# A change to a kernel

A Trainium2 kernel in raw Bass. Each change is traced through the code before it is run; then its result is given, and at the end why.

## The inputs

From the reference program:

~~~python
D_MODEL = 1024
BATCH = 1
SEQ = 512
DEPTH = 1
N_META = 16
ATTN_HEADS = 4
ATTN_HEAD_DIM = 64
ATTN_VALUE_DIM = 2 * ATTN_HEAD_DIM
ATTN_WIDTH = ATTN_HEADS * ATTN_VALUE_DIM
CONV_WIDTH = D_MODEL - ATTN_WIDTH
CONV_K = 3
MIX_WIDTH = ATTN_WIDTH + CONV_WIDTH
IN_PROJ_WIDTH = 3 * ATTN_WIDTH + 3 * CONV_WIDTH
N_EXPERTS = 16
EC_CAPACITY_FACTOR = 2
D_FF_EXPERT = 2 * D_MODEL
ROPE_THETA = 10000.0
Q_BLOCK = 128
NORM_EPS = 1e-6
DEPTH_2 = 2
CHUNK = 64
N_MEM = 256
N_A_LAYERS = DEPTH_2 // 2
N_B_LAYERS = DEPTH_2 - N_A_LAYERS
EPS = 1e-6
M_HEADS = 4
M_HEAD_DIM = D_MODEL // M_HEADS
M_WIDTH = M_HEADS * M_HEAD_DIM
CONV_W = 4
B_HEADS = 8
QK_NOPE = 128
QK_ROPE = 64
QK_HEAD = QK_NOPE + QK_ROPE
V_HEAD = 128
B_WIDTH = B_HEADS * V_HEAD
Q_LORA = 384
KV_LORA = 256
MEM_HEADS = 4
MEM_HEAD_DIM = 128
MEM_WIDTH = MEM_HEADS * MEM_HEAD_DIM
A_IN = 2 * M_WIDTH + 3 * M_WIDTH + 2 * M_HEADS + 2 * MEM_WIDTH
B_IN = Q_LORA + B_WIDTH + 2 * MEM_WIDTH
A_MIX = M_WIDTH + MEM_WIDTH
def setup_inputs(seed=0):
    out = dict(first_inputs(seed))
    for name, value in second_inputs(seed + 1).items():
        if name != "x":
            out[name + "_2"] = value
    return out
def setup_inputs(seed=0):
    import zlib
    import numpy as np
    out = dict(_drawn_inputs(seed))
    spreads = {}
    factors = {'lambda_q1': 8.0,
     'attn_subln_g': 4.578,
     'ffn_norm_g': 4.658,
     'a_norm_2': 6.581,
     'a_conv_b_2': 64.0,
     'a_ig_bias_2': 200.0,
     'a_h_norm_2': 8.0,
     'b_norm_2': 8.0,
     'b_q_lat_norm_2': 8.0,
     'b_q_gain_2': 8.0,
     'kv_norm_2': 8.0,
     'kv_lat_norm_2': 8.0,
     'k_gain_2': 8.0,
     'mem_norm_2': 8.0,
     'mem_q_gain_2': 8.0,
     'mem_k_gain_2': 8.0}
    for name, (base, spread) in spreads.items():
        noise = np.random.default_rng([zlib.crc32(name.encode()), seed]).standard_normal(out[name].shape)
        drawn = base * np.exp(spread * noise) if base else spread * noise
        out[name] = __import__('jax').numpy.asarray(drawn.astype(out[name].dtype))
    for name, factor in factors.items():
        out[name] = (out[name] * factor).astype(out[name].dtype)
    return out
~~~

## The kernel

This version passes the check below. Parts that the changes do not touch are left out, as marked.

~~~python
from contextlib import ExitStack
import numpy as np
import concourse.bass as bass
from concourse import mybir
F32 = mybir.dt.float32
F32R = mybir.dt.float32r
U32 = mybir.dt.uint32
ALU = mybir.AluOpType
ACT = mybir.ActivationFunctionType
AX = mybir.AxisListType
P = 128
D = 1024
KD = D // P
META = 16
SEQ = 512
L1 = META + SEQ
TILES1 = [(i * P, min(P, L1 - i * P)) for i in range(-(-L1 // P))]
TILES2 = [(i * P, P) for i in range(SEQ // P)]
HALF1 = L1 // 2
EPS = 1e-6
LAM_INIT = 0.2
AH, AV = 4, 128
NE = 16
CAP = 2 * L1 // NE
FF = 2 * D
FH = FF // 2
ROUNDS = -(-CAP // 8)
MEM = 256
MH, MDH = 4, 256
MW = MH * MDH
MEMH, MEMD = 4, 128
BH = 8
NOPE, ROPE = 128, 64
QKH = NOPE + ROPE
QL, KVL = 384, 256
NEG = -1.0e30
SLOT = 2048
NSLOT = 12
NPIECE, NSPLIT = 6, 3
MIXING = ([(5120, 8), (5128, 256), (5384, 256), (5640, 256), (5896, 256)] + [(256 * i, 256) for i in range(12)]
          + [(start + 256 * i, 256) for i in range(4) for start in (4096, 3072)])
TWO_PI = 2.0 * np.pi
PI_A = 6.28125
PI_B = float(np.float32(np.round((TWO_PI - PI_A) * 2 ** 19) / 2 ** 19))
PI_C = float(np.float32(TWO_PI - PI_A - PI_B))
ROUND = 12582912.0
def fixed_tables():
    i = np.arange(P)
    ident = np.eye(P)
    rot = np.zeros((P, P))
    for m in range(P):
        if m % 64 < 32:
            rot[m + 32, m] = -1.0
        else:
            rot[m - 32, m] = 1.0
    upto = (i[:, None] <= i[None, :])
    ones = np.ones((P, P))
    after = (i[:, None] > i[None, :])
    causal = np.where(i[None, :] > i[:, None], NEG, 0.0)
    chunk = np.where(i[None, :] // 64 > i[:, None] // 64, NEG, 0.0)
    freq = (np.float32(10000.0) ** (-np.arange(0, 64, 2, dtype=np.float32) / np.float32(64))).astype(np.float32)
    freqs = np.broadcast_to(freq[None, :], (P, 32))
# ... lines 63 to 69 stand in the diff
    def __init__(self, sem):
        self.sem, self.count = sem, 0
    def on(self, engine):
        def step(ins):
            self.count += 1
            ins.then_inc(self.sem, 1)
            engine.wait_ge(self.sem, self.count)
        return step
class Machine:
    def __init__(self, nc, ctx, dram):
        self.nc, self.ctx, self.dram = nc, ctx, dram
        self.stage, self.stage_sems, self.cooling, self.cleared = 0, [], [], []
        self.ps = ctx.enter_context(nc.psum_tensor("ps", [P, 8, 512], F32))
        self.ring_at = 16640
        self.keep_at = self.ring_at + NSLOT * SLOT * 4
        self.keep_end = self.keep_at
        self.ring = self.at("ring", [P, NSLOT, SLOT], self.ring_at)
        self.low_ring = self.ring_at + 6 * SLOT * 4
        self.pieces = self.at("pieces", [P, NPIECE, SLOT], self.low_ring)
        self.high = self.at("pieces_high", [P, NSPLIT, SLOT], self.ring_at, F32R)
        self.low_part = self.at("pieces_low", [P, NSPLIT, SLOT], self.ring_at + NSPLIT * SLOT * 4, F32R)
        self.gaps = [self.ring_at + 3 * SLOT * 4 * i + 2 * SLOT * 4 for i in range(2)]
        self.masks = self.keep("masks", [P, 7 * P + 32])
        self.ident = self.masks[:, 0:P]
        self.rot = self.masks[:, P:2 * P]
        self.upto = self.masks[:, 2 * P:3 * P]
        self.after = self.masks[:, 3 * P:4 * P]
        self.causal = self.masks[:, 4 * P:5 * P]
        self.chunk = self.masks[:, 5 * P:6 * P]
        self.ones = self.masks[:, 6 * P:7 * P]
        self.freqs = self.masks[:, 7 * P:7 * P + 32]
        self.cols = self.keep("cols", [P, 2, P])
        self.eps = self.keep("eps", [P, 1])
        self.lam = self.keep("lam", [P, 1])
        self.gpe = self.keep("gpe", [P, 2, ROPE])
        self.gate_bias = self.keep("gate_bias", [P, 2 * MH])
        self.arena = self.keep_end
        self.dve_steps = Steps(self.lasting("dve_step"))
        self.act_steps = Steps(self.lasting("act_step"))
        self.pool_steps = Steps(self.lasting("pool_step"))
        self.block_loaded = [self.lasting("block_loaded0"), self.lasting("block_loaded1")]
        self.block_free, self.first_sent = {}, {}
        self.first_loaded = self.lasting("first_loaded")
        self.sent = 0
        self.taken = 0
        self.blocks = []
        self.experts_sent = 0
        self.expert_loaded = [self.lasting(f"expert_loaded{i}") for i in range(NPIECE)]
    def lasting(self, name):
        return self.ctx.enter_context(self.nc.semaphore(name))
    def sem(self, name):
        s = self.nc.alloc_semaphore(name)
        self.stage_sems.append(s)
        return s
    def clear_early(self, sems):
        self.stage_sems = [s for s in self.stage_sems if all(s is not x for x in sems)]
        for s in sems:
            self.nc.gpsimd.sem_clear(s)
# ... lines 128 to 133 left out
        self.cooling, self.cleared, self.stage_sems = self.cleared + self.stage_sems, [], []
        self.stage += 1
    def at(self, name, shape, offset, dt=F32):
        return self.nc.alloc_sbuf_tensor_at(name, shape, dt, offset=offset)
    def keep(self, name, shape, dt=F32):
        t = self.at(name, shape, self.keep_end, dt)
        size = 4 * int(np.prod(shape[1:]))
        self.keep_end += -(-size // 32) * 32
        return t
    def area(self, name, shape, offset, dt=F32):
        assert self.arena + offset + 4 * int(np.prod(shape[1:])) <= 229344, name
        return self.at(name, shape, self.arena + offset, dt)
    def low(self, name, shape, offset):
        assert offset + 4 * int(np.prod(shape[1:])) <= 6 * SLOT * 4
# ... lines 148 to 208 left out
        self.count = self.done = self.place = self.before = None
class SplitGemm:
    def __init__(self, m, name, jobs, slots, banks=8, bank_order=None, bank_waits=None):
# ... lines 212 to 222 left out
        count, n_ready, ring, last_in = {"act": 0, "dve": 0}, 0, 0, {}
        for j, job in enumerate(jobs):
            _, k, cols = self.block(j)
            n_units = self.main_units(j)
            self.first_unit.append(len(self.units))
# ... lines 228 to 233 left out
            for unit in new:
# ... lines 235 to 247 left out
                self.units.append(unit)
# ... lines 249 to 307 left out
    def products(self, pe, after=None, start=0, stop=None):
# ... lines 309 to 362 left out
        ins = self.jobs[unit.job]["take"](None, unit.u, self.psum(unit))
# ... lines 364 to 367 left out
    def split(self, which, engine, after=None, start=0):
# ... lines 369 to 404 left out
class PairGemm(SplitGemm):
# ... lines 406 to 412 left out
    def psum(self, unit):
        pair = self.m.ps[:, 2 * unit.bank:2 * unit.bank + 2, :]
        if self.jobs[unit.job]["kind"] == "features":
            return pair[:, :, 0:HALF1]
        tiles = TILES1[2 * unit.u:2 * unit.u + 2]
        return pair[0:tiles[0][1], 0:len(tiles), 0:256]
    def multiply(self, pe, unit, w, a, first, last):
        psum, u = self.psum(unit), unit.u
        for i, (x, y) in enumerate(((0, 0), (0, 1), (1, 0))):
            for b in range(psum.shape[1]):
                if self.jobs[unit.job]["kind"] == "features":
                    lhs, rhs = w[:, x, u * P:(u + 1) * P], a[:, y, b * HALF1:(b + 1) * HALF1]
# ... lines 425 to 429 left out
class FeatureGemm:
    def __init__(self, m, name, kept, takes, pair, slots):
        self.m, self.kept, self.takes = m, kept, takes
        self.ns, self.n_steps = len(slots), 2 * len(takes)
        self.psum = m.ps[:, pair:pair + 2, 0:HALF1]
# ... lines 435 to 456 left out
    def multiply(self, pe, s):
# ... lines 458 to 462 left out
        for i in range(4):
            k = 4 * a + i
            for n, (x, y) in enumerate(((0, 0), (0, 1), (1, 0))):
                for b in range(2):
                    ins = pe.matmul(self.psum[:, b, :], w[:, x, i, :], self.kept[:, k, y, b * HALF1:(b + 1) * HALF1],
# ... lines 468 to 482 left out
def first_layer_stage(m, tok, hn, qk, v, raw, turns, rot_work, kept, slots, late_slots, mixed, names, at, start_at, scales_at,
                      out_slots, load_early, beside):
    others = len(m.stage_sems)
    nc, ps, dram = m.nc, m.ps, m.dram
    nt = len(TILES1)
    halved = lambda t: t.rearrange("p (a b) -> p a b", a=2)
    scale = 64.0 ** -0.5
    tok_junk = m.area("n1_junk", [P, D], start_at)
    stage = m.area("gain_rows", [P, 2, P], start_at + 4096)
    lq = m.area("lambda_rows", [P, 4, 64], start_at + 5120)
    lw = m.area("lambda_work", [P, 2, 64], start_at + 6144)
    ls = m.area("lambda_sums", [P, 4], start_at + 6656)
    mix_rows = m.area("mix_rows", [KD, P], start_at + 6688)
    mix_cols = m.area("mix_cols", [P, KD], start_at + 7200)
    diagonal = m.area("n1_diagonal", [P, L1], start_at + 7232)
    tok_ss = m.area("n1_ss", [P, 3, nt], start_at + 10272)
    scales = m.area("n1_scales", [P, L1], scales_at)
    n1 = {name: m.sem("n1_" + name) for name in
          "cleared first small mix_turned mix_taken squared root inverse turned evicted diagonal spread spread_taken".split()}
    wide = m.lasting("n1_wide")
    gains_turned, gains_taken = m.sem("gains_turned"), m.sem("gains_taken")
    sums, lambda_exps, lambda_ready = m.sem("lambda_sums_ready"), m.sem("lambda_exps_ready"), m.sem("lambda_ready")
    turns_loaded = m.sem("turns_loaded")
    tokens = [m.sem(f"tokens{t}_loaded") for t in range(nt)]
    came = [32] + [16] * (nt - 1)
    order = (0, 1, 2, 4, 3)
    to, m.col_of, loads = 0, {}, []
    for name, src in names:
        k = src.shape[0]
        if to < P and to + k > P:
            to = P
        m.col_of[name] = to
        loads.append((src, to // P, to % P, k))
        to += k
    assert to <= 2 * P
    n_small = 1 + len(loads)
    def take_qk(n0, scale=1.0):
        return lambda step, u, psum: nc.scalar.activation(halved(qk[:, n0 + u, :]), psum, ACT.Copy, scale=scale)
    def take_raw(n):
        return lambda psum: nc.vector.tensor_tensor(halved(raw[:, n, :]), psum, halved(scales[:]), ALU.mult)
    def take_v(c):
        def f(step, u, psum):
            if c == 0 and u == 0:
                nc.scalar.wait_ge(n1["inverse"], 1)
            for b in range(psum.shape[1]):
                rows, t = psum.shape[0], 2 * u + b
                ins = nc.scalar.activation(v[0:rows, t, 256 * c:256 * (c + 1)], psum[:, b, :], ACT.Copy,
                                           scale=tok_ss[0:rows, 2, t:t + 1])
            return ins
        return f
    takes = [("features", "act", take_qk(2 * i, scale if i < 2 else 1.0)) for i in range(4)]
    takes += [("tokens", "act", take_v(c)) for c in range(2)]
    takes += [("features", "dve", lambda step, u, psum, i=i: take_raw(i + u)(psum)) for i in (0, 4)]
    jobs = [dict(kind=kind, act=hn, engine=engine, take=take, early=True) for kind, engine, take in takes]
    jobs[0]["ready"] = {0: [(n1["evicted"], 2 * nt - 1)], 4: [(n1["evicted"], 2 * nt)]}
    for j, job in enumerate(jobs):
        job["split" if j else "keep"] = lambda k: kept[:, k]
    g = PairGemm(m, "in1", jobs, slots, banks=3)
    late = FeatureGemm(m, "late1", kept, [take_raw(i) for i in (8, 9, 2, 6, 10, 3, 7, 11)], 6, late_slots)
# ... lines 542 to 549 stand in the diff
    e = m.area("da_e", [P, 3, 2, L1], at)
    at += 24 * L1
    st = m.area("da_st", [P, 4, 8], at)
    ss = m.area("da_ss", [P, 3, len(TILES1) * AH], at + 128)
    qz = m.area("da_qz", [P, 3, 2, P], at + 384)
    junk = m.area("da_junk", [P, AV], at + 3456)
    shifted = m.area("da_conv", [P, L1], at + 3968)
    spare = m.low_ring + 64 * L1
    pt = m.at("da_pt", [P, 2, len(TILES1), P], spare)
    o = m.at("da_o", [P, len(TILES1), AH, AV], spare + 8 * len(TILES1) * P)
    s = {name: m.sem("da_" + name) for name in
         "scored maxed q_ready exped weights turned pt_ready summed o_ready squared root scaled o_turned cleared "
         "mixed_taken convolved".split()}
    nu = len(units)
    ready = {AH + c: [(s["convolved"], c + 1)] for c in range(4)}
    ready[AH].append((s["scored"], 2 * nu))
    ready[0] = [(s["mixed_taken"], nt)]
    bank_waits = {i: [(s["exped"], 2 * nu)] for i in range(4)}
    bank_waits.update({i: [(s["pt_ready"], nu)] for i in (4,)})
    bank_waits.update({i: [(s["mixed_taken"], nt)] for i in (5, 6)})
    own = m.stage_sems[others:]
    out = out_gemm(m, "out1", mixed, tok, TILES1, out_slots, ready, [4, 5, 6, 0, 1, 2, 3, 7], banks=7,
                   bank_waits=bank_waits)
    out_on_tensor, out_on_scalar, out_on_vector = beside
    o_bank = lambda t: 5 + t % 3
    rows = lambda u: TILES1[units[u][1]][1]
    pair = lambda i: slice(2 * i, 2 * i + 2)
    with nc.Block() as block:
        @block.sync
        def _(sp):
            x = dram["x"][0]
            sp.dma_start(m.masks[:, 0:P], dram["masks"][:, 0:P]).then_inc(n1["first"], 16)
            sp.dma_start(mix_rows[:], dram["mix_norm_g"][0].rearrange("(k p) -> k p", p=P)).then_inc(n1["first"], 16)
            sp.dma_start(tok[0:META, 0, :], dram["meta_tokens"]).then_inc(tokens[0], 16)
            sp.dma_start(tok[META:P, 0, :], x[0:P - META, :]).then_inc(tokens[0], 16)
            for t in order[1:]:
                t0, n = TILES1[t]
                sp.dma_start(tok[0:n, t, :], x[t0 - META:t0 - META + n, :]).then_inc(tokens[t], 16)
            m.send_blocks(sp, 1)
            sp.wait_ge(n1["cleared"], 1)
            for src, g_, to, k in loads:
                sp.dma_start(stage[to:to + k, g_, :], src).then_inc(n1["small"], 16)
            sp.dma_start(m.masks[:, P:], dram["masks"][:, P:]).then_inc(n1["small"], 16)
            sp.dma_start(turns[:], dram["turns"]).then_inc(turns_loaded, 16)
            m.send_blocks(sp, 18)
            sp.wait_ge(late.used, late.n_steps)
            load_early(sp)
            out.send(sp)
        @block.tensor
        def _(pe):
            def turn_tokens():
                pe.wait_ge(n1["first"], 32)
                pe.transpose(ps[:, 4, 0:KD], mix_rows[:], m.ident[0:KD, 0:KD]).then_inc(n1["mix_turned"], 1)
                u = 0
                for t in order:
                    n = TILES1[t][1]
                    pe.wait_ge(tokens[t], came[t])
                    for half in range(2):
                        if u >= 4:
                            pe.wait_ge(n1["evicted"], u - 3)
                        for k in range(4):
                            f = 4 * half + k
                            ins = pe.transpose(ps[:, u % 4, k * P:k * P + n], tok[0:n, t, f * P:(f + 1) * P],
                                               m.ident[0:n, 0:n])
                        ins.then_inc(n1["turned"], 1)
                        u += 1
            def spread_scales():
                pe.wait_ge(n1["small"], 16 * n_small)
                pe.wait_ge(n1["diagonal"], nt)
                for a in range(2):
                    ins = pe.matmul(ps[:, 6 + a, 0:HALF1], m.ones, diagonal[:, a * HALF1:(a + 1) * HALF1],
                                    start=True, stop=True)
                ins.then_inc(n1["spread"], 1)
            def turn_gains():
                pe.wait_ge(n1["spread_taken"], 3)
# ... lines 625 to 637 stand in the diff
                pe.wait_ge(s["q_ready"], 2 * u + 3)
                if u:
                    pe.wait_ge(s["exped"], 2 * u + i - 1)
                else:
                    pe.wait_ge(g.out["dve"], 2 + i)
                for a in range(2):
                    ins = pe.matmul(ps[0:n, 2 * i + a, 0:HALF1], qz[:, u % 3, i, 0:n],
                                    qk[:, 4 + h, a * HALF1:(a + 1) * HALF1], start=True, stop=True)
                ins.then_inc(s["scored"], 1)
            def turn(u, tiles):
                n = rows(u)
                if 0 in tiles:
                    pe.wait_ge(s["weights"], u + 1)
                    if u == 0:
                        pe.wait_ge(g.out["dve"], 4)
                elif u >= 1:
                    pe.wait_ge(s["o_ready"], u)
                for k in tiles:
                    k0, w = TILES1[k]
                    ins = pe.transpose(ps[0:w, 4 + k // 4, (k % 4) * P:(k % 4) * P + n],
                                       e[0:n, u % 3, 0, k0:k0 + w], m.ident[0:n, 0:n])
                ins.then_inc(s["turned"], 1)
            def values(u):
                h, t = units[u]
                n = TILES1[t][1]
                pe.wait_ge(s["pt_ready"], u + 1)
                for k, (k0, w) in enumerate(TILES1):
                    ins = pe.matmul(ps[0:n, 5, 0:AV], pt[0:w, u % 2, k, 0:n],
                                    v[0:w, k, h * AV:(h + 1) * AV], start=(k == 0), stop=(k == nt - 1))
# ... lines 667 to 676 stand in the diff
                if u in step_of:
                    late.multiply(pe, step_of[u])
                if u < nu:
                    scores(u, 0)
                if u >= 2:
                    turn(u - 2, range(4, 5))
                if u < nu:
                    scores(u, 1)
                if u >= 2:
                    values(u - 2)
            for i in range(len(step_of), late.n_steps):
                late.multiply(pe, i)
            def turn_o(t):
                n = TILES1[t][1]
                pe.wait_ge(s["scaled"], t + 1)
                if t == 0:
                    pe.wait_ge(s["o_ready"], nu)
                    pe.wait_ge(late.took, late.n_steps // 2)
                if t >= 3:
                    pe.wait_ge(s["mixed_taken"], t - 2)
                for h in range(AH):
                    ins = pe.transpose(ps[:, o_bank(t), h * P:h * P + n], o[0:n, t, h, :], m.ident[0:n, 0:n])
                ins.then_inc(s["o_turned"], 1)
            out.products(pe, stop=1)
            for t in range(3):
                turn_o(t)
            out.products(pe, start=1, stop=2)
            for t in range(3, nt):
                turn_o(t)
            out.products(pe, out_on_tensor(pe), start=2)
        @block.scalar
        def _(act):
            def exps(u, i):
                n = rows(u)
                b = u % 3
                act.wait_ge(s["maxed"], 2 * u + i + 1)
                if u >= 3:
                    act.wait_ge(s["turned"], 2 * (u - 2))
                nc.scalar.activation(e[0:n, b, i, :].rearrange("p (a c) -> p a c", a=2),
                                     ps[0:n, pair(i), 0:HALF1], ACT.Exp, bias=st[0:n, u % 4, i:i + 1],
                                     accum_out=st[0:n, u % 4, 2 + i:3 + i]).then_inc(s["exped"], 1)
            def take_turned(u):
                n = rows(u)
                act.wait_ge(s["turned"], 2 * u + 1)
                nc.scalar.activation(pt[:, u % 2, 0:4, 0:n],
                                     ps[:, 4, :].rearrange("p (k c) -> p k c", k=4)[:, :, 0:n], ACT.Copy)
            def take_last_turned(u):
                n, w = rows(u), TILES1[-1][1]
                act.wait_ge(s["turned"], 2 * u + 2)
                nc.scalar.activation(pt[0:w, u % 2, 4, 0:n], ps[0:w, 5, 0:n], ACT.Copy).then_inc(s["pt_ready"], 1)
            def take_values(u):
                h, t = units[u]
                n = TILES1[t][1]
                act.wait_ge(s["summed"], u + 1)
                nc.scalar.activation(o[0:n, t, h, :], ps[0:n, 5, 0:AV], ACT.Copy,
                                     scale=st[0:n, u % 4, 4:5]).then_inc(s["o_ready"], 1)
            def squares():
                act.wait_ge(n1["cleared"], 1)
                nc.scalar.activation(tok_ss[:, 1, 0:1], m.eps[:], ACT.Sqrt)
                for i, t in enumerate(order):
                    n = TILES1[t][1]
                    act.wait_ge(tokens[t], came[t])
                    nc.scalar.activation(tok_junk[0:n, :], tok[0:n, t, :], ACT.Square, scale=D ** -0.5,
                                         accum_out=tok_ss[0:n, 0, t:t + 1]).then_inc(n1["squared"], 1)
                    act.wait_ge(n1["squared"], i + 1)
            def root():
                nc.scalar.activation(tok_ss[:, 1, :], tok_ss[:, 0, :], ACT.Sqrt, bias=m.eps[:, 0:1]).then_inc(n1["root"], 1)
            def exp_lambda():
                act.wait_ge(sums, 2)
                nc.scalar.activation(ls[:, 2:4], ls[:, 0:2], ACT.Exp).then_inc(lambda_exps, 1)
            squares()
            work = {2: [root], 20: [exp_lambda]}
            for i in range(late.ns):
                work.setdefault(n_early - 2 + i, []).append(lambda i=i: late.high_of(act, i))
            g.split("act", act, work)
            for u in range(nu + 2):
                if u >= 2:
                    take_turned(u - 2)
                i = step_of.get(u)
                if u >= 2:
                    take_last_turned(u - 2)
                if u < nu:
                    exps(u, 0)
                if u >= 2:
                    take_values(u - 2)
                if u < nu:
                    exps(u, 1)
                if i is not None and i + late.ns < late.n_steps:
                    late.high_of(act, i + late.ns)
            out.highs(act, 0)
            act.wait_ge(s["squared"], nu)
            nc.scalar.activation(ss[:, 1, :], ss[:, 0, :], ACT.Sqrt, bias=m.eps[:, 0:1]).then_inc(s["root"], 1)
            out.split("act", act, out_on_scalar(act), start=1)
        @block.vector
# ... lines 771 to 782 stand in the diff
                n, b = rows(u), u % 3
                of = lambda c, w=1: st[0:n, u % 4, c:c + w]
                dve.wait_ge(s["exped"], 2 * u + 2)
                step(nc.vector.reciprocal(of(4, 2), of(2, 2)))
                step(nc.vector.scalar_tensor_tensor(out=of(6), in0=of(5), scalar=m.lam[0:n, :], in1=of(2),
                                                    op0=ALU.mult, op1=ALU.mult))
                nc.vector.scalar_tensor_tensor(out=e[0:n, b, 0, :], in0=e[0:n, b, 1, :], scalar=of(6),
                                               in1=e[0:n, b, 0, :], op0=ALU.mult,
                                               op1=ALU.add).then_inc(s["weights"], 1)
            def squares(u):
                h, t = units[u]
                n = TILES1[t][1]
                dve.wait_ge(s["o_ready"], u + 1)
                nc.vector.tensor_tensor_reduce(
                    out=junk[0:n, :], in0=o[0:n, t, h, :], in1=o[0:n, t, h, :], scale=1.0 / AV, scalar=0.0,
                    op0=ALU.mult, op1=ALU.add,
                    accum_out=ss[0:n, 0, t * AH + h:t * AH + h + 1]).then_inc(s["squared"], 1)
                dve.wait_ge(s["squared"], u + 1)
            def maxima(u):
                n = rows(u)
                for i in range(2):
                    dve.wait_ge(s["scored"], 2 * u + i + 1)
                    nc.vector.tensor_reduce(st[0:n, u % 4, i:i + 1], ps[0:n, pair(i), 0:HALF1],
                                            AX.XY, ALU.max, negate=True).then_inc(s["maxed"], 1)
            def take_tokens():
                dve.wait_ge(n1["mix_turned"], 1)
                nc.vector.tensor_copy(mix_cols[:], ps[:, 4, 0:KD]).then_inc(n1["mix_taken"], 1)
                dve.wait_ge(n1["mix_taken"], 1)
                u = 0
                for t in order:
                    t0, n = TILES1[t]
                    for half in range(2):
                        dve.wait_ge(n1["turned"], u + 1)
                        bank = ps[:, u % 4, :].rearrange("p (k c) -> p k c", k=4)[:, :, 0:n]
                        gain = spread(mix_cols[:, 4 * half:4 * half + 4], n)
                        nc.vector.tensor_tensor(hn[:, 4 * half:4 * half + 4, t0:t0 + n], bank, gain,
                                                ALU.mult).then_inc(n1["evicted"], 1)
                        u += 1
            def invert():
                dve.wait_ge(n1["root"], 1)
                nc.vector.reciprocal(tok_ss[:, 2, :], tok_ss[:, 1, :]).then_inc(n1["inverse"], 1)
                dve.wait_ge(n1["inverse"], 1)
                for t, (t0, n) in enumerate(TILES1):
                    nc.vector.tensor_scalar(diagonal[:, t0:t0 + n], m.ident[:, 0:n], tok_ss[:, 2, t:t + 1], None,
                                            ALU.mult).then_inc(n1["diagonal"], 1)
            def take_scales():
                dve.wait_ge(n1["spread"], 1)
                dve.wait_ge(turns_loaded, 16)
                spread_out = ps[:, 6:8, 0:HALF1]
                nc.vector.tensor_copy(halved(scales[:]), spread_out).then_inc(n1["spread_taken"], 1)
                for i in range(2):
                    nc.vector.tensor_tensor(halved(turns[:, i, :]), spread_out, halved(turns[:, i, :]),
                                            ALU.mult).then_inc(n1["spread_taken"], 1)
                dve.wait_ge(n1["spread_taken"], 3)
            def take_gains():
                dve.wait_ge(gains_turned, 1)
                nc.vector.tensor_copy(m.cols[:].rearrange("p a b -> p (a b)"), ps[:, 6, 0:2 * P]).then_inc(gains_taken, 1)
                dve.wait_ge(gains_taken, 1)
                step(nc.vector.tensor_scalar(m.col("subln"), m.col("subln"), 1.0 - LAM_INIT, None, ALU.mult))
# ... lines 842 to 850 left out
                step(nc.vector.tensor_scalar(m.lam[:], m.lam[:], -LAM_INIT, None, ALU.add))
                dve.sem_inc(lambda_ready, 1)
            nc.vector.memset(m.eps[:], EPS)
            nc.vector.memset(tok_ss[:], 1.0)
            nc.vector.memset(ss[:], 1.0).then_inc(s["cleared"], 1)
            nc.vector.memset(stage[:], 0.0).then_inc(n1["cleared"], 1)
            dve.wait_ge(s["cleared"], 1)
            dve.wait_ge(n1["cleared"], 1)
            take_tokens()
            after = {3: [invert], 8: [take_scales], 11: [take_gains], 18: [sum_lambda], 24: [take_lambda]}
            for n in range(8):
                after.setdefault(turn_at[n] + 3, []).append(lambda n=n: turn(n))
            for i in range(late.ns):
                after.setdefault(n_early - 2 + i, []).append(lambda i=i: late.low_of(dve, i))
            g.split("dve", dve, after)
            for u in range(nu + 4):
                if 1 <= u <= nu:
                    combine(u - 1)
                i = step_of.get(u)
                if i is not None and i % 2:
                    late.take(dve, i // 2)
                if u < nu:
                    maxima(u)
                if u >= 4:
                    squares(u - 4)
                if i is not None and i + late.ns < late.n_steps:
                    late.low_of(dve, i + late.ns)
            def take_o(tiles):
                for t in tiles:
                    t0, n = TILES1[t]
                    dve.wait_ge(s["o_turned"], t + 1)
                    bank = ps[:, o_bank(t), :].rearrange("p (k c) -> p k c", k=4)[:, :, 0:n]
                    nc.vector.tensor_scalar(mixed[:, 0:AH, t0:t0 + n], bank, m.col("subln"), None,
                                            ALU.mult).then_inc(s["mixed_taken"], 1)
            out.lows(dve, 0)
            dve.wait_ge(s["root"], 1)
            step(nc.vector.reciprocal(ss[:, 2, :], ss[:, 1, :]))
            for t, (_, n) in enumerate(TILES1):
                nc.vector.tensor_tensor(o[0:n, t], o[0:n, t], spread(ss[0:n, 2, t * AH:(t + 1) * AH], AV),
                                        ALU.mult).then_inc(s["scaled"], 1)
            late.take(dve, late.n_steps // 2 - 1)
            dve.wait_ge(late.took, late.n_steps // 2)
            out.lows(dve, 1)
            take_o(range(3))
            out.lows(dve, 2)
            take_o(range(3, nt))
            out.split("dve", dve, out_on_vector(dve), start=3)
        @block.gpsimd
        def _(pool):
            step = m.pool_steps.on(pool)
            p = nc.gpsimd
            pool.wait_ge(tokens[order[-1]], came[order[-1]])
            for i, name in enumerate(("lambda_q1", "lambda_k1", "lambda_q2", "lambda_k2")):
                pool.dma_start(lq[:, i, :], dram[name].to_broadcast([P, 64])).then_inc(wide, 16)
            for i, src in enumerate((dram["b_q_gain_2"], dram["k_gain_2"].unsqueeze(0))):
                pool.dma_start(m.gpe[:, i, :], src[:, NOPE:].to_broadcast([P, ROPE])).then_inc(wide, 16)
            for i, name in enumerate(("a_ig_bias_2", "a_fg_bias_2")):
                pool.dma_start(m.gate_bias[:, MH * i:MH * (i + 1)],
# ... lines 909 to 914 stand in the diff
                t0, n = TILES1[t]
                if u >= 3:
                    pool.wait_ge(s["scored"], 2 * (u - 2))
                for i in range(2):
                    d = slice(64 * i, 64 * i + 64)
                    p.tensor_copy(qz[d, u % 3, i, 0:n], qk[d, h, t0:t0 + n]).then_inc(s["q_ready"], 1)
                    pool.wait_ge(s["q_ready"], 2 * u + i + 2)
            work = iter(())
            for u in range(nu):
                queries(u)
                if u in chunks:
                    for ins in work:
                        step(ins)
                    if chunks[u][0]:
                        pool.sem_inc(s["convolved"], 1)
                    c, needs = chunks[u]
                    pool.wait_ge(late.took, needs)
                    work = convolution(m, raw, mixed, shifted[:], c)
                for _, ins in zip(range(2), work):
                    step(ins)
            for ins in work:
                step(ins)
            pool.sem_inc(s["convolved"], 1)
            pool.wait_ge(late.took, late.n_steps // 2)
            for ins in convolution(m, raw, mixed, raw[:, 0, :], 3):
                step(ins)
            pool.sem_inc(s["convolved"], 1)
            pool.wait_ge(out.high, out.high_count(len(out.steps)))
            pool.wait_ge(out.low, out.low_count(len(out.steps)))
            pool.wait_ge(out.used, KD + 1)
            m.clear_early(own)
def out_gemm(m, name, mixed, x, tiles, slots, ready=None, order=None, **banks):
    def take(c):
        def f(step, u, psum):
            to = x[0:tiles[u][1], u, c * 512:(c + 1) * 512]
            return m.nc.vector.tensor_tensor(to, psum, to, ALU.add)
        return f
    more = {"order": order} if order else {}
    return SplitGemm(m, name, [dict(kind="tokens", act=mixed, tiles=tiles, engine="dve", take=take(c), ready=ready or {},
                                    **more) for c in range(2)], slots, **banks)
def out_stage(m, name, mixed, x, tiles, slots, ahead=2, tail=None, banks=8, beside=(None, None, None), head=None,
              ready=None):
    out_gemm(m, name, mixed, x, tiles, slots, ready, banks=banks).stage(ahead, tail, *beside, head=head)
class KeptGemm(SplitGemm):
    def __init__(self, m, name, jobs, slots, banks, dve_steps, weights=None):
        self.dve_steps, self.given = dve_steps, weights
        self.pool_low = m.sem(f"{name}_pool_low")
        super().__init__(m, name, jobs, slots, banks=banks)
    def place_splits(self, slots):
        self.w_split = [self.m.at(f"{self.name}_w{i}", [P, 2, 512], at, F32R) for i, at in enumerate(slots)]
    def block(self, j):
        return (None, KD, 512)
    def count_blocks(self):
        if not self.given:
            for j in range(len(self.jobs)):
                self.m.block_free[self.first + j] = (self.m.stage, self.used, KD * (j + 1))
            self.m.taken += len(self.jobs)
    def weights(self, s):
# ... lines 973 to 1046 left out
def memory_rows(m, mem_x, mem_split, at):
    nc, ps = m.nc, m.ps
# ... lines 1049 to 1070 left out
    def on_scalar(act):
# ... lines 1072 to 1087 left out
        work = {4: [squares], 6: [scale]}
        for pair in range(4):
            work.setdefault(FIRST + 3 + 2 * pair, []).append(lambda pair=pair: highs(pair))
        return work
    def on_vector(dve):
# ... lines 1093 to 1102 left out
        work = {5: [invert]}
        for pair in range(4):
            work.setdefault(FIRST + 3 + 2 * pair, []).append(lambda pair=pair: lows(pair))
# ... lines 1106 to 1113 left out
def router_stage(m, h, w, w_loaded, mem_split, mk_rows, mv, ht, normed, small, slots, first_rows, xg):
    nc, ps = m.nc, m.ps
# ... lines 1116 to 1121 left out
    at = small + 416 + 4 * SETS * L1
# ... lines 1123 to 1149 left out
    with nc.Block() as block:
# ... lines 1151 to 1161 left out
        def _(pool):
# ... lines 1163 to 1165 left out
            nc.gpsimd.indirect_dma_start(
                out=xg[:], out_offset=None, in_=m.xhat[:],
                in_offset=bass.IndirectOffsetOnAxis(ap=first_rows[:, 0:1], axis=0)).then_inc(m.gathered, 16)
# ... lines 1169 to 1295 left out
class FinalWork:
# ... lines 1297 to 1320 left out
    def on_tensor(self, pe):
        m, s, ps = self.m, self.s, self.m.ps
# ... lines 1323 to 1344 left out
        work = {1: [lambda: place(0), lambda: place(1)], 2: [lambda: place(2)], 4: [lambda: place(3)]}
        work[0] = [lambda: self.keys.turn(pe)]
        work[7] = [lambda: pe.wait_ge(self.keys.ready, 2)]
        for u in range(8):
            work.setdefault(14 if u == 6 else 12 + u // 2, []).append(lambda u=u: turn(u))
# ... lines 1350 to 1353 left out
        count = 0
# ... lines 1355 to 1395 left out
        step = m.dve_steps.on(dve)
# ... lines 1397 to 1441 left out
def experts_stage(m, at, memory, final, rows_in, xg, mk):
    nc, ps = m.nc, m.ps
# ... lines 1444 to 1474 left out
    m.scattered = m.lasting("ex_scattered")
# ... lines 1476 to 1487 left out
    with nc.Block() as block:
# ... lines 1489 to 1716 left out
        def _(pool):
            def gather(count):
                wait_counted(pool, rows_ready, count - 1, pool_passed)
                nc.gpsimd.indirect_dma_start(
                    out=xg[:], out_offset=None, in_=m.xhat[:],
                    in_offset=bass.IndirectOffsetOnAxis(ap=rows_in[:, 0:1], axis=0)).then_inc(gathered, 16)
            def scatter(e):
                wait_counted(pool, y_done, e + 1, pool_passed)
                nc.gpsimd.indirect_dma_start(
                    out=m.resid[:], out_offset=bass.IndirectOffsetOnAxis(ap=rows_out[:, 0:1], axis=0),
# ... lines 1727 to 1742 left out
    nc, ps = m.nc, m.ps
# ... lines 1744 to 1895 left out
def mixing_stage(m, hn, qk, v, y, mq, mk, mv, x, gained, r, at, out_slots, beside):
    nc, ps = m.nc, m.ps
# ... lines 1898 to 1904 left out
    to = m.area("ml_tanh", [P, 2, SEQ], at + 18496)
# ... lines 1906 to 1920 left out
    reach = m.area("xl_reach", [P, 4, 4, MH], at + 384)
# ... lines 1922 to 1986 left out
    ready[0].append((s["scored"], 16))
# ... lines 1988 to 1998 left out
    def add(work, at, f):
        work.setdefault(at, []).append(f)
# ... lines 2001 to 2008 left out
    with nc.Block() as block:
# ... lines 2010 to 2019 left out
        def _(pe):
# ... lines 2021 to 2055 left out
            def scores(u):
# ... lines 2057 to 2063 left out
                for k in range(2):
                    ins = pe.matmul(ps[:, 5, 0:(t + 1) * P], qk[:, 2 * h + k, t * P:(t + 1) * P],
                                    qk[:, 8 + 2 * h + k, 0:(t + 1) * P], start=(k == 0), stop=(k == 1))
# ... lines 2067 to 2140 left out
        def _(act):
            def silu(n):
                act.wait_ge(s["conv_done"], n + 1)
                nc.scalar.activation(qk[:, n, :], acc[:, n % 2, :], ACT.Silu,
# ... lines 2145 to 2228 left out
        def _(dve):
# ... lines 2230 to 2390 left out
            for u, (h, t) in enumerate(units):
                work.setdefault(begin(h, t) + 8, []).insert(0, lambda u=u: squares(u))
# ... lines 2393 to 2406 left out
def latent_stage(m, x, xt, kt, kpt, qt, qpt, v, y, mqt, slots):
    nc, ps = m.nc, m.ps
# ... lines 2409 to 2428 left out
    ang = m.area("ro_ang", [P, 4, 32], 55296 + 64)
    turns = m.area("ro_k", [P, 4, 32], 55296 + 576)
    cos = m.area("ro_cos", [P, 4, 32], 55296 + 1088)
    sin = m.area("ro_sin", [P, 4, 32], 106496 + 512)
    at = 106496
# ... lines 2434 to 2467 left out
    cleared = m.sem("qpt_cleared")
# ... lines 2469 to 2518 left out
    def add(work, s, f):
        work.setdefault(s, []).append(f)
    with nc.Block() as block:
# ... lines 2522 to 2602 left out
        def _(act):
# ... lines 2604 to 2617 left out
            def sine():
                act.wait_ge(reduced, 1)
                nc.scalar.activation(cos[:], ang[:], ACT.Sin, scale=0.5)
                nc.scalar.activation(sin[:], ang[:], ACT.Sin).then_inc(sines, 1)
# ... lines 2622 to 2707 left out
        def _(dve):
# ... lines 2709 to 2725 left out
            def angles():
                dve.wait_ge(pos_loaded, 64)
                step(nc.vector.tensor_copy(posf[:], pos[:]))
                step(tt(ang[:], spread(posf[:], 32), m.freqs.unsqueeze(1).to_broadcast([P, 4, 32]), ALU.mult))
                step(ts(turns[:], ang[:], 1.0 / TWO_PI, None, ALU.mult))
                step(ts(turns[:], turns[:], ROUND, None, ALU.add))
                step(ts(turns[:], turns[:], -ROUND, None, ALU.add))
            def reduce_angles():
                for part in (PI_A, PI_B, PI_C):
                    step(stt(out=ang[:], in0=turns[:], scalar=-part, in1=ang[:], op0=ALU.mult, op1=ALU.add))
                ts(ang[:], ang[:], 3.1415925, -3.1415925, ALU.min, ALU.max).then_inc(reduced, 1)
            def rotation(g1, g2, to_cos, to_sin):
                g1, g2 = [x.unsqueeze(1).to_broadcast([P, 4, 32]) for x in (g1, g2)]
                tt(to_cos[:, :, 0:32], cos[:], g1, ALU.mult)
                tt(to_cos[:, :, 32:64], cos[:], g2, ALU.mult)
                stt(out=to_sin[:, :, 0:32], in0=sin[:], scalar=-1.0, in1=g2, op0=ALU.mult, op1=ALU.mult)
                return tt(to_sin[:, :, 32:64], sin[:], g1, ALU.mult)
            def build_tables():
                dve.wait_ge(sines, 1)
                step(tt(cos[:], cos[:], cos[:], ALU.mult))
                step(ts(cos[:], cos[:], -2.0, 1.0, ALU.mult, ALU.add))
# ... lines 2747 to 2863 left out
def two_blocks(nc, dram):
    with ExitStack() as ctx:
# ... lines 2866 to 2872 left out
        def columns(w, widths, start=0):
            k = w.shape[0] // P
            for c in widths:
                m.blocks.append((w[:, start:start + c], k, c))
# ... lines 2877 to 2923 left out
        qk = m.area("qk1", [P, KD, L1], 20480 + feat)
        v = m.area("v1", [P, len(TILES1), AH * AV], 20480 + 2 * feat)
        at = 20480 + 2 * feat + 10240
        raw = m.area("raw1", [P, 12, L1], at)
        turns = m.area("turns1", [P, 2, L1], at + 48 * L1)
        work = at + 56 * L1
        rot_work = m.area("rot_work", [P, 2, L1], work)
# ... lines 2931 to 2937 left out
        router_w_loaded = m.lasting("router_w_loaded")
# ... lines 2939 to 2942 left out
        first_layer_stage(m, h, hn, qk, v, raw, turns, rot_work, kept, m.gaps + [m.arena + work + 8 * L1], late_slots,
# ... lines 2944 to 2950 left out
        m.gathered = m.lasting("ex_gathered")
        m.high_done, m.low_done = m.lasting("ex_high_done"), m.lasting("ex_low_done")
# ... lines 2953 to 2959 left out
        m.memory_loaded = [m.lasting(f"mem_weights_loaded{i}") for i in range(2)]
        grow = m.area("fin_gain", [P, D], 86016)
        m.grow_loaded = m.lasting("fin_gain_loaded")
# ... lines 2963 to 2972 left out
        qk = m.low("qk2", [P, 16, SEQ], 16384)
# ... lines 2974 to 2976 left out
        work = 81920
        mixing_stage(m, hn, qk, v, y, mq, mk[0], mv[0], x, gained, roots, work,
# ... lines 2979 to 2992 left out
        for hd in range(BH):
            for t in range(4):
                c, w = slice(t * P, (t + 1) * P), (t + 1) * P
                units.append(dict(scores=[(qt[:, hd, c], kt[:, hd, 0:w]), (qpt[:, hd, c], kpt[:, hd // 2, 0:w])],
# ... lines 2997 to 3016 left out
def kernel(**inputs):
# ... lines 3018 to 3023 left out
    masks, turns, numbers = fixed_tables()
    given = {name: _np.ascontiguousarray(inputs[name]) for name in INPUTS}
    given["masks"], given["turns"], given["numbers"] = masks, turns, numbers
# ... lines 3027 to 3029 left out
    dram["out"] = nc.dram_tensor("out_0", (1, SEQ, D), _mybir.dt.float32, kind="ExternalOutput").ap()
# ... lines 3031 to 3033 left out
~~~

## The check

Each version is built for the chip and then run in the instruction-level simulator with its race detector on. The run must end, and the outputs must be finite and agree with the reference within bounds. A version can fail by a data race, a semaphore race, a deadlock, NaN or inf, wrong values, a read of memory that it has not written, or a refusal by the build. The simulator fills memory that was never written with NaN and refuses most reads of bytes that still belong to an earlier tile.

## Change 1, to the kernel above

~~~diff
--- before.py
+++ after.py
@@ -63,7 +63,8 @@
     masks = np.concatenate([ident, rot, upto, after, causal, chunk, ones, freqs], axis=1).astype(np.float32)
     ang = (np.arange(L1, dtype=np.float32)[:, None] * freq[None, :]).astype(np.float32)
     ang = np.concatenate([ang] * 4, axis=1).T
-    turns = np.stack([np.cos(ang), np.sin(ang)], axis=1).astype(np.float32)
+    sign = np.where(i % 64 < 32, -1.0, 1.0)[:, None]
+    turns = np.stack([np.cos(ang), sign * np.sin(ang)], axis=1).astype(np.float32)
     numbers = np.arange(META, L1, dtype=np.float32)[None, :]
     return np.ascontiguousarray(masks), np.ascontiguousarray(turns), np.ascontiguousarray(numbers)
 class Steps:
@@ -542,8 +543,9 @@
     step_of = {u: i for i, u in enumerate((0, 1, 2, 3, 5, 6, 8, 10, 11, 13, 15, 16, 18, 20))}
     chunks = {4: (0, 1), 8: (1, 2), 15: (2, 5)}
     n_early = len(g.steps)
-    rotated = m.sem("in1_rotated")
+    swapped = [m.sem(f"in1_swapped{i}") for i in range(2)]
     rot_taken = m.sem("in1_rot_taken")
+    rot_added = m.sem("in1_rot_added")
     qk_turned = m.sem("in1_qk_turned")
     turn_at = [g.units[n].place + 1 + 3 * (n % 2) for n in range(8)]
     units = [(h, t) for h in range(AH) for t in range(len(TILES1))]
@@ -625,13 +627,6 @@
                 for i in range(2):
                     ins = pe.transpose(ps[:, 6, i * P:(i + 1) * P], stage[:, i, :], m.ident)
                 ins.then_inc(gains_turned, 1)
-            def rotate(n):
-                pe.wait_ge(g.out["act"], n + 1)
-                pe.wait_ge(*((rot_taken, n) if n else (gains_taken, 1)))
-                for a in range(2):
-                    ins = pe.matmul(ps[:, 6 + a, 0:HALF1], m.rot, qk[:, n, a * HALF1:(a + 1) * HALF1],
-                                    start=True, stop=True)
-                ins.then_inc(rotated, 1)
             def scores(u, i):
                 h, t = units[u]
                 n = TILES1[t][1]
@@ -667,10 +662,8 @@
                 ins.then_inc(s["summed"], 1)
             turn_tokens()
             work = {5: [spread_scales], 8: [turn_gains]}
-            for n in range(8):
-                work.setdefault(turn_at[n], []).append(lambda n=n: rotate(n))
             g.products(pe, work)
-            pe.wait_ge(rot_taken, 8)
+            pe.wait_ge(gains_taken, 1)
             for u in range(nu + 2):
                 if u >= 2:
                     turn(u - 2, range(4))
@@ -771,12 +764,13 @@
         def _(dve):
             step = m.dve_steps.on(dve)
             def turn(n):
-                dve.wait_ge(rotated, n + 1)
-                nc.vector.tensor_tensor(halved(rot_work[:, n % 2, :]), ps[:, 6:8, 0:HALF1],
-                                        halved(turns[:, 1, :]), ALU.mult).then_inc(rot_taken, 1)
+                dve.wait_ge(swapped[n % 2], 4 * 16 * (n // 2 + 1))
+                nc.vector.tensor_tensor(rot_work[:, n % 2, :], rot_work[:, n % 2, :], turns[:, 1, :],
+                                        ALU.mult).then_inc(rot_taken, 1)
                 step(nc.vector.tensor_tensor(qk[:, n, :], qk[:, n, :], turns[:, 0, :], ALU.mult))
                 dve.wait_ge(rot_taken, n + 1)
-                step(nc.vector.tensor_tensor(qk[:, n, :], qk[:, n, :], rot_work[:, n % 2, :], ALU.add))
+                nc.vector.tensor_tensor(qk[:, n, :], qk[:, n, :], rot_work[:, n % 2, :], ALU.add).then_inc(rot_added, 1)
+                dve.wait_ge(rot_added, n + 1)
                 if n == 7:
                     dve.sem_inc(qk_turned, 1)
             def combine(u):
@@ -909,6 +903,15 @@
                                dram[name].to_broadcast([P, MH])).then_inc(wide, 16)
             p.memset(qz[:], 0.0).then_inc(s["q_ready"], 1)
             pool.wait_ge(s["q_ready"], 1)
+            def swap(n):
+                pool.wait_ge(g.out["act"], n + 1)
+                if n >= 2:
+                    pool.wait_ge(rot_added, n - 1)
+                for b in range(4):
+                    here, there = 32 * b, 32 * (b ^ 1)
+                    pool.dma_start(rot_work[here:here + 32, n % 2, :], qk[there:there + 32, n, :]).then_inc(swapped[n % 2], 16)
+            for n in range(8):
+                swap(n)
             pool.wait_ge(qk_turned, 1)
             def queries(u):
                 h, t = units[u]
~~~

### Trace

1. Hunks in order.
 - `fixed_tables`: the sine half of `turns` gains a per-row sign, -1 where `i % 64 < 32`.
 - Semaphores: `rotated` goes; `swapped[0..1]` and `rot_added` arrive.
 - Tensor: `rotate(n)` (matmul with `m.rot` into banks 6 and 7) and its work entries go.
 - Tensor: `pe.wait_ge(rot_taken, 8)` becomes `pe.wait_ge(gains_taken, 1)`.
 - Vector: `turn(n)` waits on `swapped`, reads `rot_work` instead of PSUM, and signals `rot_added`.
 - Pool: `swap(n)` issues four 32-partition DMAs from `qk` to `rot_work`, for n = 0..7.

2. Is the arithmetic equal? The old matmul gives, for row m, the sum over k of `rot[k, m]` times `qk[k]`. For m % 64 < 32 that is -qk[m+32]; otherwise it is qk[m-32].
 The DMA has `here, there = 32 * b, 32 * (b ^ 1)`: block 0 takes 32..63, block 1 takes 0..31, block 2 takes 96..127, block 3 takes 64..95. The permutation matches. The sign is now in the table: rows 0..31 and 64..95 get -1, the others +1.
 `sign` is [128,1], `ang` after `.T` is [128, 528], and the stack is [128, 2, 528], as before. `take_scales` multiplies both halves by the token scales, which commutes with the sign. Values agree.

3. Are the new operands legal? The SWDGE copy is fp32 to fp32, SBUF to SBUF; dim 0 has 32 partitions and the free run is 528 elements (2112 bytes). There is no cast and no PSUM. Partition movement goes through dim 0 only, on each side.
 The vector multiply takes `rot_work[:, n % 2, :]` and `turns[:, 1, :]`, all [128, 528], both starting at partition 0. Writing in place over exactly the input is elementwise. Two more semaphores net; the left-out lines hide the total, and the Trainium skill's 256 gives no printed sum to test.

4. Does the DMA read finished `qk`? `pool.wait_ge(g.out["act"], n + 1)` stands before the four DMAs. Jobs 0 to 3 are the features jobs taken by the scalar engine, two units each, and `take_qk(2 * i)` writes row `n0 + u`. Count 1 means row 0 is written, count 4 row 3, count 8 row 7. The removed `rotate` used the same count for the same row.

5. Can the wait on `swapped` be met early? The Trainium skill warns that DMAs sharing a semaphore can fill each other's count, so intermediate values prove nothing. For n = 0 the wait is 4*16*1 = 64, exactly the four DMAs of `swap(0)`. `swap(2)` also uses `swapped[0]`, but it first does `pool.wait_ge(rot_added, 1)`, which `turn(0)` supplies only after its own wait for 64 passed.
 Middle trip n = 5: `swapped[1]` must reach 64*3 = 192; swaps 1, 3, 5 total 192, and `swap(7)` waits for `rot_added` 6, signalled by `turn(5)`. Last, n = 7: 256 from four swaps. Only full totals are ever awaited, and a later group cannot join early.

6. Are `qk` and `rot_work` safe against overwriting? In `turn(n)` the vector engine rewrites `qk[:, n, :]` only after all four DMAs landed, so their reads are over. Reuse of a `rot_work` half by `swap(n)` needs `rot_added >= n - 1`, meaning the add of `turn(n - 2)` has completed.
 Within `turn(n)`, the in-place product is followed by `dve.wait_ge(rot_taken, n + 1)`, the cosine product by `step`, and the sum by `dve.wait_ge(rot_added, n + 1)`. The same-engine hazards are closed by those waits.

7. Which waits left with `rotate`? It held PE until `gains_taken`, and then until each `rot_taken`, to protect banks 6 and 7. Nothing rotates into those banks now. `spread_scales` fills both; `turn_gains` waits for `spread_taken` 3, meaning all three readers have finished; then it fills bank 6, read by `take_gains`. The new `pe.wait_ge(gains_taken, 1)` puts `late.multiply`, whose pair starts at 6, after that read.

8. Did `rot_taken >= 8` also guard the scores? `scores(0, 0)` reads `qk[:, 4]` after `q_ready >= 3`. Counts beyond the first come from `queries`, which runs after `pool.wait_ge(qk_turned, 1)`; `dve.sem_inc(qk_turned, 1)` follows the wait for `rot_added` 8. The chain vector, Pool, PE stays whole.
 Score banks 0 to 3 are still guarded by `pe.wait_ge(g.out["dve"], 2 + i)`: with 18 units over three pairs taken in rotation, dve unit 2 is unit 15 on pair 0, unit 3 is unit 16 on pair 1. The count matches that rotation.

9. Could the queues lock? Pool first waits for the last tokens, issues small loads, clears `qz`, then swaps. `swap(2)` needs `turn(0)`, which needs `swap(0)`, already issued. `turn(n)` on the vector queue needs scalar take n, at `units[n].place`, which needs PE unit n.
 The old vector wait needed PE to reach `turn_at[n]`, at least one step later, and then the same scalar take. The new demand on PE is weaker. Other Pool work before the swaps depends on nothing in `turn`, and `queries` always came after `qk_turned`.

10. Does `turn(0)` still follow `take_scales`, since it reads the scaled `turns`? No printed wait in `turn` says so; queue order behind the wait that ends `take_scales`, `dve.wait_ge(n1["spread_taken"], 3)`, does. In the passing version `turn(0)` depended through PE on `gains_taken`, which the same vector queue produces at step 11, so `turn(0)` must lie after `take_gains`, and hence after step 8. The step placement is unchanged.

11. `rot_work` is now first written earlier: after scalar take 1 instead of after `take_gains`. Could another tile still live there? It sits at `work`, 8*528 = 4224 bytes, and the third split slot begins right after it at `work + 8 * L1`. `start_at` is in left-out lines, so overlap with `gain_rows` or `n1_diagonal` cannot be excluded by sum. `lambda_rows` is read at step 18, among the old turns, and the token scales are read later still, which makes a partial overlap unlikely; no printed line shows one.

12. Is the early clear safe? `own` covers the new semaphores. Pool clears after `out.low`'s full count, issued by the vector engine after all its `turn` waits; Pool's own waits precede the clear, and `out.used >= KD + 1` follows PE's `gains_taken` wait.

13. No printed line yields a fault. The riskiest new access is the DMA into `rot_work` while the vector engine still uses the other half; `pool.wait_ge(rot_added, n - 1)` closes it, and `dve.wait_ge(swapped[n % 2], 4 * 16 * (n // 2 + 1))` closes the reverse direction. The remaining doubt is the hidden placement from step 11. The forecast is a pass.

Verdict before the run: it passes the check (chance of passing: 85 in 100).

### Result

The version failed with a semaphore race.

~~~text
SemaphoreRace: Pool (I-3817) drains, which waits for semaphore $156  to reach 256, the software DGE's count for the DMAs it queued on it, but the semaphore is at 0 after being decremented or cleared by Pool (I-3783) without a dma_reset: on hardware Pool is still waiting (dma_reset the semaphore before clearing it).
~~~

## Trying a fix

The message says that the Pool drain I-3817 still expects $156 at 256, the software DGE's count of DMAs queued on it, but Pool I-3783 had cleared it without a dma_reset. Each `swapped` semaphore receives four swaps of four `pool.dma_start` calls, each adding 16: 4 * 4 * 16 = 256. The count did arrive, since `turn` waits for it. The changed line makes both with `m.sem`, so they join `m.stage_sems`, then `own`, and `m.clear_early(own)` runs `sem_clear` on them. Step 12 judged only consumer order. A repair can keep Pool-queued DMA semaphores out of that clear. `n1_wide`, the stage's other such semaphore, is already `m.lasting`; the same allocation fits both elements and needs no reset protocol. `rot_added` counts vector instructions and may stay cleared.

~~~diff
--- before.py
+++ after.py
@@ -544,5 +544,5 @@
     chunks = {4: (0, 1), 8: (1, 2), 15: (2, 5)}
     n_early = len(g.steps)
-    swapped = [m.sem(f"in1_swapped{i}") for i in range(2)]
+    swapped = [m.lasting(f"in1_swapped{i}") for i in range(2)]
     rot_taken = m.sem("in1_rot_taken")
     rot_added = m.sem("in1_rot_added")
~~~

Neither `swapped` semaphore enters `own` or `m.stage_sems`, so both should still hold 256 at the Pool drain, as `n1_wide` keeps its count. All waits and totals stay unchanged. Two semaphores now remain allocated until the context closes, so a later stage could exhaust the supply, whose total is hidden. The early write to `rot_work` over an unseen placement is the other remaining risk. A pass is more likely than either failure. Chance of passing: 83 in 100.

The patched version passed the check.

The pass confirms that keeping both `swapped` semaphores out of the early clear removes the race. It also shows that the build accepted the two longer-lived semaphores and that the earlier write to `rot_work` caught no fault under the check; the patched version was not run on a chip. This is a cure: the Pool copies, waits and totals all stay, with no added order. It gives up the early clear of two semaphores.

## Why change 1 failed

The rule comes from the message: a semaphore that Pool-queued DMAs increment may not be decremented or cleared without a `dma_reset` while a later Pool drain still waits for their full count. The message says that on hardware Pool would still be waiting; that was not run.

Before the change, the Pool loads printed in `first_layer_stage` counted on `wide = m.lasting("n1_wide")`, which stays outside `stage_sems`, and the rotation used no DMA at all.

The trace in hindsight. Step 12 visited the deciding call and closed it wrongly. It said that `own` covers the new semaphores, which is true, and then asked only whether the waits came before the clear. It treated a semaphore as free once its last `wait_ge` has passed. For one fed by Pool DMAs, the drain also looks at its final value. Step 13's "No printed line yields a fault" was therefore false too, and the hidden placement was not the only remaining doubt. Step 13 also names the wrong half of `rot_work`: `pool.wait_ge(rot_added, n - 1)` orders `swap(n)` after the use of the same half by `turn(n - 2)`, as step 6 says, and the other half needs no such wait.

The printed code gave the hint. In `first_layer_stage`, among many `m.sem` calls, the semaphore for Pool's existing loads is lasting; `m.gathered`, fed by Pool's `indirect_dma_start`, is lasting too. Semaphores such as `tokens`, fed by `sp.dma_start`, come from `m.sem`. Step 3 named the copy as SWDGE, and step 5 worked out the final total, but neither fact was carried to the clear.

The counts in steps 5 and 8 and the 4224 bytes of step 11 hold on recounting. Step 11's doubt about placement was not what failed: the patched version passed with `rot_work` where it was.

To carry over. When a change adds Pool-issued DMAs, follow their completion semaphore to every `sem_clear` or decrement as well as to its waits: by this checker's message, clearing or decrementing it without `dma_reset` ahead of a Pool drain that still looks for the full DMA count leaves that drain waiting.
